# A change to a kernel

A Trainium2 kernel in Tile. Each change is traced through the code before it is run; then its result is given, and at the end why.

## The inputs

From the reference program:

~~~python
D_MODEL = 1024
BATCH = 1
SEQ = 256
DEPTH = 2
N_A = DEPTH // 2
N_B = DEPTH - N_A
D_FF = 2816
LRU_WIDTH = D_MODEL
LRU_BLOCKS = 4
LRU_BW = LRU_WIDTH // LRU_BLOCKS
CONV_W = 4
LRU_C = 8.0
N_HEADS = 16
HEAD_DIM = 64
D_ATTN = N_HEADS * HEAD_DIM
Q_BLOCK = 128
EPS = 1e-6
GRID_W = 64
CTX_LEN = 256
FOUR_GROUPS = 4
FOUR_GC = D_MODEL // 8
FOUR_WIDTH = FOUR_GROUPS * FOUR_GC
NA_HEADS = 8
NA_HEAD_DIM = D_MODEL // 16
NA_WIDTH = NA_HEADS * NA_HEAD_DIM
NA_WIN_ROWS = 8
NA_WIN_COLS = 16
POOL_SIZES = (2, 4, 8, 16)
POOL_GC = D_MODEL // len(POOL_SIZES)
MLP_HIDDEN = 4 * D_MODEL
N_MOD = 6
RMS_EPS = 1e-6
N_EVEN = (DEPTH + 1) // 2
N_ODD = DEPTH // 2
_drawn_inputs = setup_inputs
def setup_inputs(seed=0):
    out = dict(first_inputs(seed))
    for name, value in second_inputs(seed + 1).items():
        if name != "x":
            out[name + "_2"] = value
    return out
def setup_inputs(seed=0):
    import zlib
    import numpy as np
    out = dict(_drawn_inputs(seed))
    spreads = {}
    factors = {'ffn1_norm': 8.0,
     'mix_norm': 4.568,
     'a_b_r': 8.0,
     'a_b_i': 8.0,
     'kv_norm': 5.112,
     'k_norm': 8.0,
     'q_norm': 8.0,
     'ffn2_norm': 8.0,
     'norm1_g_2': 7.466,
     'norm2_g_2': 14.7,
     'q_norm_g_2': 24.853,
     'k_norm_g_2': 8.0,
     'rpb_2': 64.0,
     'pool_scale_2': 28.168}
    for name, (base, spread) in spreads.items():
        noise = np.random.default_rng([zlib.crc32(name.encode()), seed]).standard_normal(out[name].shape)
        drawn = base * np.exp(spread * noise) if base else spread * noise
        out[name] = __import__('jax').numpy.asarray(drawn.astype(out[name].dtype))
    for name, factor in factors.items():
        out[name] = (out[name] * factor).astype(out[name].dtype)
    return out
~~~

## The kernel

This version passes the check below. Parts that the changes do not touch are left out, as marked.

~~~python
from contextlib import ExitStack
import numpy as np
import concourse.bass as bass
import concourse.tile as tile
from concourse import mybir
F32 = mybir.dt.float32
F32R = mybir.dt.float32r
AF = mybir.ActivationFunctionType
ALU = mybir.AluOpType
AX = mybir.AxisListType
P = 128
S = 256
D = 1024
DFF = 2816
HID = 4096
EPS = 1e-6
BIG = 1e30
FLUSH_AT, FLUSH_T = 4, 6
ACT, SHORT, ACC = 32, 7, 2
SHORT_LIVED = frozenset(("gs", "junk", "mn", "mr", "mv", "n", "on", "p", "pT", "q", "rp", "s", "sg", "sq", "st", "wT", "y"))
PIECE = 1024
STEPS, STEP_GROUP = ((2, 1), (3, 1)), 3
TICKS = (0, 3)
WARM, SETUP = 15, 2
STICK_LAG, EVEN_LAG = (3, 6), (3, 6)
STICK_LOAD, STICK_PART = (8, 9, 15, 16), (14, 15, 16, 17)
STICK_Q, STICK_N = (None, None), ((0, 2), (0, 1))
EVEN_LOAD, EVEN_PART = (6, 8, 10, 12), (14, 15, 16, 17)
EVEN_F = (0, 2, 5, 6, 7, 8)
def _chunks(n):
    out = []
    c = 0
    while c < n:
        w = min(512, n - c)
        out.append((c, w))
        c += w
    return out
def _groups(rows, w):
    kt, per = rows // P, 2048 // w
    return [(k, min(per, kt - k)) for k in range(0, kt, per)]
def _pack_tile(w, k0, nk, c0, wd):
    return w[k0 * P : (k0 + nk) * P, c0 : c0 + wd].reshape(nk, P, wd).transpose(1, 0, 2).reshape(P, nk * wd)
def _plan(rows, cols):
    off, plan = 0, []
    for c0, wd in _chunks(cols):
        parts = []
        for k0, nk in _groups(rows, wd):
            parts.append((k0, nk, off))
            off += P * nk * wd
        plan.append((c0, wd, parts))
    return plan, off
def _pack(w):
    plan, total = _plan(*w.shape)
    out = np.empty(total, w.dtype)
    for c0, wd, parts in plan:
        for k0, nk, off in parts:
            out[off : off + P * nk * wd] = _pack_tile(w, k0, nk, c0, wd).reshape(-1)
    return out
def _col(v):
    return np.asarray(v).reshape(-1, P).T
def _turned(x):
    return np.ascontiguousarray(x.T.reshape(4, 2, P, S).transpose(0, 2, 1, 3).reshape(4 * P, 2 * S))
_WEIGHTS = {}
# ... lines 64 to 77 left out
_VECS = {}
def _vec_table():
    names = []
    for l in range(2):
        names += [(f"ffn1_norm{l}", 8), (f"mix_norm{l}", 8), (f"ffn2_norm{l}", 8), (f"norm1{l}", 8), (f"norm2{l}", 8)]
        names += [(f"b_mod{l}", 48)]
    names += [("kv_norm", 8), ("conv_w", 32), ("conv_b", 8), ("b_r", 8), ("b_i", 8), ("lam", 8)]
    names += [("pool_scale", 8), ("k_norm", 1), ("q_norm", 1), ("k_norm2", 1), ("q_norm2", 1)]
    off = 0
    for n, w in names:
        _VECS[n] = (off, w)
        off += w
    return off
_NV = _vec_table()
def _layout(inputs):
# ... lines 93 to 96 left out
    for name, (src, l, _, _) in _WEIGHTS.items():
# ... lines 98 to 102 left out
    vec = np.zeros((P, _NV), np.float32)
    def put(name, cols):
        o, w = _VECS[name]
        vec[:, o : o + w] = cols
# ... lines 107 to 120 left out
    for name, src in (("k_norm", "k_norm"), ("q_norm", "q_norm"), ("k_norm2", "k_norm_g_2"), ("q_norm2", "q_norm_g_2")):
# ... lines 122 to 124 left out
    for name, src in (("wr", "a_w_r"), ("wi", "a_w_i")):
# ... lines 126 to 133 left out
    bias = np.empty((2, 64, 8, 6, 64), np.float32)
# ... lines 135 to 137 left out
    bias = bias.reshape(P, 2, 4, 384)
# ... lines 139 to 150 left out
    for gi, w in enumerate((2, 4, 8, 16)):
        lo, hi = np.clip(n - w // 2, 0, S), np.clip(n + w - w // 2, 0, S)
        for t in range(S):
            pool[gi, lo[t] : hi[t], t] = 1.0 / (hi[t] - lo[t])
            pool[gi, t, t] -= 1.0
    pool = pool.reshape(4, 2, P, S).transpose(2, 0, 1, 3).reshape(P, 8 * S)
# ... lines 157 to 159 left out
    return a
def v2(t):
    return t.rearrange("p (b n) -> p b n", b=2)
class _Kernel:
    def __init__(self, ctx, tc, dram, out, stop=None):
        self.tc, self.nc, self.dram, self.out, self.stop = tc, tc.nc, dram, out, stop
        pool = lambda name, bufs, **k: ctx.enter_context(tc.tile_pool(name=name, bufs=bufs, **k))
        self.const = pool("const", 1)
        self.raw_p = pool("raw", 4)
        self.hi_p = pool("hi", 4)
        self.lo_p = pool("lo", 4)
        self.act_p = pool("act", ACT)
        self.acc_p = pool("acc", ACC)
        self.sm_p = pool("sm", 6)
        self.ps = pool("ps", 6, space=bass.MemoryType.PSUM)
        self.pt = pool("pt", 2, space=bass.MemoryType.PSUM)
        self.background = []
        self.deferred = []
# ... lines 178 to 181 left out
    def vec(self, name, k=0, n=None):
        o, w = _VECS[name]
        return self.vecs[:, o + k : o + (w if n is None else k + n)]
    def slot(self, name, dtype=F32, shape=(P, 512)):
        tag, bufs = ("t", SHORT) if name in SHORT_LIVED else ("a", ACT)
        return self.act_p.tile(list(shape), dtype, tag=tag, name=name, bufs=bufs)
    def pair(self):
        return self.slot("ah", F32R), self.slot("al", F32R)
    def behind(self, ins):
        return self.tc.issue_after(ins.ins)
    def bank(self, name="mm"):
        return self.ps.tile([P, 512], F32, tag="mm", name=name)
    def tbank(self, name="tr"):
        return self.pt.tile([P, 512], F32, tag="tr", name=name)
    def split(self, src, hi, lo):
        nc = self.nc
        one = nc.scalar.activation(out=hi, in_=src, func=AF.Copy)
        return one, nc.vector.tensor_tensor(out=lo, in0=src, in1=hi.bitcast(F32), op=ALU.subtract)
    def raw_tile(self):
        return self.raw_p.tile([P, 2048], F32, tag="raw", name="raw")
    def raw(self, name, off, n):
        if (name, off) in self.early:
            return self.early.pop((name, off))
        t = self.raw_tile()
        self.nc.sync.dma_start(t[:, :n], self.dram[name][off : off + P * n].rearrange("(p n) -> p n", p=P))
        return t
    def wsplit(self, t, n, small):
        hi = self.hi_p.tile([P, 2048], F32R, tag="hi", name="hi")
        lo = self.lo_p.tile([P, 2048], F32R, tag="lo", name="lo")
        piece = 512 if small else PIECE
        for i in range(0, n, piece):
            sl = slice(i, min(n, i + piece))
            self.split(t[:, sl], hi[:, sl], lo[:, sl])
        return hi, lo
    def parts(self, name, parts, wd, pins=(), rider=None):
        out = []
        for k0, nk, off in parts:
            small = (name, off) in self.early
            raw = self.raw(name, off, nk * wd)
            with ExitStack() as stack:
                for ins in pins:
                    stack.enter_context(self.behind(ins))
                hi, lo = self.wsplit(raw, nk * wd, small)
            for j in range(nk):
                sl = slice(j * wd, (j + 1) * wd)
                out.append((k0 + j, hi[:, sl], lo[:, sl]))
                if rider is not None:
                    rider(k0 + j, raw[:, sl])
        return out
    def chunk(self, name, i, pins=(), rider=None):
        _, rows, cols = _WEIGHTS[name][1:]
        plan, _ = _plan(rows, cols)
        _, wd, parts = plan[i]
        return wd, self.parts(name, parts, wd, pins, rider)
    def shifted_chunk(self, name, i, sh):
        acc = self.acc_p.tile([P, 512], F32, tag="acc", name="acc")
        def rider(k, w):
            self.scaled_sum(acc, w, sh[:, k : k + 1], k == 0)
        return self.chunk(name, i, rider=rider), acc
    def scaled_sum(self, acc, w, s, first):
        if first:
            self.nc.vector.tensor_scalar(out=acc, in0=w, scalar1=s, scalar2=None, op0=ALU.mult)
        else:
            self.nc.vector.scalar_tensor_tensor(out=acc, in0=w, scalar=s, in1=acc, op0=ALU.mult, op1=ALU.add)
    def chunk_ff(self, name, part, c, pins=()):
        base = part * P * (D // P) * DFF
        c0, wd = _chunks(DFF)[c]
        parts = [(k0, nk, base + P * (D // P) * c0 + P * k0 * wd) for k0, nk in _groups(D, wd)]
        return wd, self.parts(name, parts, wd, pins)
    def mm_token(self, ps, a, t, w, first, last, lo=None):
        nc = self.nc
        k, wh, wl = w
        ah, al = a[k // 2]
        o = (k % 2) * S + t * P
        ah, al = ah[:, o : o + P], al[:, o : o + P]
        if lo != 1:
            nc.tensor.matmul(ps, lhsT=ah, rhs=wh, start=first, stop=False)
            nc.tensor.matmul(ps, lhsT=ah, rhs=wl, start=False, stop=False)
        if lo != 0:
            nc.tensor.matmul(ps, lhsT=al, rhs=wh, start=False, stop=last)
    def mm_turned(self, ps, a, b, w, first, last, lo=None):
        nc = self.nc
# ... lines 264 to 268 left out
        ps = ps[:, (b % 2) * S : (b % 2 + 1) * S]
        mm = lambda lhsT, rhs, start, stop: nc.tensor.matmul(ps, lhsT=lhsT, rhs=rhs, start=start, stop=stop, skip_group_check=True)
        if lo != 1:
            mm(wh, ah, first, False)
            mm(wl, ah, False, False)
        if lo != 0:
            mm(wh, al, False, last)
    def defer(self, fn):
        self.deferred.append(fn)
    def flush(self, n=None):
        todo, self.deferred = self.deferred[:n], self.deferred[len(self.deferred[:n]):]
        for fn in todo:
            fn()
    def stages(self, n, *fns, fill=None):
        fill = fill or {}
        for i in range(n + max(lag for _, lag in fns)):
            if i:
                self.flush()
            for fn, lag in reversed(fns):
                if 0 <= i - lag < n:
                    fn(i - lag)
            for fn in fill.get(i, ()):
                fn()
    def unit(self, a, t, chunk, name="mm"):
        wd, ws = chunk
        ps = self.bank(name)
        n = len(self.deferred)
        for i, w in enumerate(ws):
            if i == min(FLUSH_AT, len(ws) - 1):
                self.flush(n)
            self.mm_token(ps[:, :wd], a, t, w, i == 0, i == len(ws) - 1)
        return ps
    def lead_units(self, a, chunk, name="mm"):
        wd, ws = chunk
        ps = [self.bank(name), self.bank(name)]
        with ExitStack() as stack:
            for k2 in range(len(ws) // 2):
                if k2 == 2:
                    self.flush()
                for t in range(2):
                    if (k2, t) in STEPS:
                        self.step(stack)
                    two = ws[2 * k2 : 2 * k2 + 2]
                    for lo in range(2):
                        for w in two:
                            self.mm_token(ps[t][:, :wd], a, t, w, w[0] == 0, w[0] == len(ws) - 1, lo)
        return ps
    def turned(self, a, chunk, done, name="mm", lead=False):
        wd, ws = chunk
        nb = wd // S
        if lead:
            banks = [self.bank(name) for _ in range(nb)]
            with ExitStack() as stack:
                for k2 in range(len(ws) // 2):
                    if k2 >= 2:
                        self.flush()
                    for j in range(nb):
                        if (k2, j) in STEPS:
                            self.step(stack)
                        for b in range(2):
                            two = ws[2 * k2 : 2 * k2 + 2]
                            for lo in range(2):
                                for w in two:
                                    self.mm_turned(banks[j], a, 2 * j + b, w, w[0] == 0 and b == 0, w[0] == len(ws) - 1 and b == 1, lo)
            for j in range(nb):
                done(j, banks[j])
            return
        for j in range(nb):
            ps = self.bank(name)
            for b in range(2):
                n = len(self.deferred)
                for i, w in enumerate(ws):
                    if i == FLUSH_T:
                        self.flush(n)
                    self.mm_turned(ps, a, 2 * j + b, w, i == 0, i == len(ws) - 1)
            done(j, ps)
    def transpose4(self, src, n=4):
        ps = self.tbank()
        for j in range(n):
            self.nc.tensor.transpose(ps[:, j * P : (j + 1) * P], src[:, j * P : (j + 1) * P], self.ident)
        return ps
    def split_tr(self, src, dst, half, t):
        ps = self.transpose4(src)
        for j in range(2):
            if t == 0:
                dst[2 * half + j] = self.pair()
            tr = ps[:, j * S : (j + 1) * S].rearrange("p (b n) -> p b n", b=2)
            hi, lo = (v2(z)[:, :, t * P : (t + 1) * P] for z in dst[2 * half + j])
            self.split(tr, hi, lo)
    def squares(self, k2, src):
        sq = self.slot("sq")
        self.nc.scalar.activation(out=sq, in_=src, func=AF.Square)
        if k2 == 0:
            self.acc_sq = sq
        else:
            self.nc.gpsimd.tensor_tensor(out=self.acc_sq, in0=self.acc_sq, in1=sq, op=ALU.add)
    def fold(self, sq):
        self.nc.gpsimd.tensor_tensor(out=sq[:, 0:S], in0=sq[:, 0:S], in1=sq[:, S : 2 * S], op=ALU.add)
        return sq[:, 0:S]
    def rstd(self, parts, want, tag="rs"):
        nc = self.nc
        ps = self.tbank()
        for t in range(2):
            for i, sq in enumerate(parts):
                self.norm_mm = nc.tensor.matmul(
                    ps[:, t : t + 1], lhsT=sq[:, t * P : (t + 1) * P], rhs=self.ones[:, 0:1], start=i == 0, stop=i == len(parts) - 1
                )
        ms = self.sm_p.tile([P, 2], F32, tag="ms", name="ms")
        rs = self.sm_p.tile([P, 2], F32, tag=tag, name="rs")
        nc.vector.tensor_scalar(out=ms, in0=ps[:, 0:2], scalar1=1.0 / D, scalar2=EPS, op0=ALU.mult, op1=ALU.add)
        nc.gpsimd.tensor_tensor(out=rs, in0=ms, in1=self.mhalf[:, 0:2], op=ALU.pow)
        if not want:
            return rs, None
        diag = self.slot("diag")
        nc.vector.tensor_tensor(
            out=diag[:, 0:S].rearrange("p (t n) -> p t n", t=2), in0=self.ident.unsqueeze(1).to_broadcast([P, 2, P]),
            in1=rs.unsqueeze(2).to_broadcast([P, 2, P]), op=ALU.mult,
        )
        return rs, diag
    def spread(self, diag):
        ps = self.tbank()
        self.norm_mm = self.nc.tensor.matmul(ps[:, 0:S], lhsT=self.ones, rhs=diag[:, 0:S], start=True, stop=True)
        return ps[:, 0:S]
    def later_norm(self, parts, want, done, soon=False):
        def one():
            rs, diag = self.rstd(parts, want)
            if not want:
                done(rs, None)
                return
            def two():
                r = self.slot("R")
                ps = self.spread(diag)
                if soon:
                    done(rs, r[:, 0:S], ps)
                    return
                self.nc.scalar.activation(out=r[:, 0:S], in_=ps, func=AF.Copy)
                done(rs, r[:, 0:S])
            (self.steps.append if soon else self.defer)(two)
        (self.steps.append if soon else self.defer)(one)
    def step(self, stack):
        if self.steps:
            self.steps.pop(0)()
            stack.enter_context(self.behind(self.norm_mm))
    def gained(self, src, k2, gain, turn=False):
        nc = self.nc
        hi, lo = self.pair()
        for b in range(2):
            g = gain[:, 2 * k2 + b : 2 * k2 + b + 1]
            sl = slice(b * S, (b + 1) * S)
            s = src[:, sl][:, ::-1] if turn else src[:, sl]
            one = nc.scalar.activation(out=hi[:, sl], in_=s, func=AF.Copy, scale=g)
            two = nc.vector.scalar_tensor_tensor(
                out=lo[:, sl], in0=s, scalar=g, in1=hi[:, sl].bitcast(F32), op0=ALU.mult, op1=ALU.subtract
            )
        self.gains[k2] = (one, two)
        return hi, lo
    def set_norm(self, rs, r):
        self.rs, self.R = rs, r
    def prep(self, gain, k2, xT, want=True):
        xT[k2] = self.gained(self.x[k2], k2, self.vec(gain))
        self.squares(k2, self.x[k2])
        if k2 == 3:
            self.later_norm([self.fold(self.acc_sq)], want, self.set_norm)
    def load(self):
        nc = self.nc
        con = self.const.tile([P, 3 * P], F32, name="con")
        self.x = [self.const.tile([P, 512], F32, name=f"x{k}") for k in range(4)]
        self.vecs = self.const.tile([P, _NV], F32, name="vecs")
        self.ones = self.const.tile([P, P], F32, name="ones")
        nc.gpsimd.memset(self.ones, 1.0)
        self.mhalf = self.const.tile([P, 16], F32, name="mhalf")
        nc.scalar.activation(out=self.mhalf, in_=self.ones[:, 0:16], func=AF.Copy, scale=-0.5)
        warm = self.tbank()
        for _ in range(WARM):
            nc.tensor.matmul(warm[:, 0:P], lhsT=self.ones, rhs=self.ones, start=True, stop=True)
        nc.sync.dma_start(self.vecs, self.dram["vec"])
        first = [self.raw_tile() for _ in range(2)]
        for k in range(4):
            nc.sync.dma_start(self.x[k], self.dram["x"][k * P : (k + 1) * P])
            src = self.dram["f1a0"][(k // 2) * P * 2048 : (k // 2 + 1) * P * 2048].rearrange("(p n) -> p n", p=P)
            for i in range(2):
                sl = slice((k % 2) * 1024 + i * 512, (k % 2) * 1024 + (i + 1) * 512)
                nc.sync.dma_start(first[k // 2][:, sl], src[:, sl])
        for i in range(2):
            self.early["f1a0", i * P * 2048] = first[i]
# ... lines 454 to 457 left out
    def tick(self):
        if self.background:
            self.background.pop(0)()
    def residual(self, k2, ps, scale, blocks=(0, 1)):
        nc = self.nc
        x = self.x[k2]
        if isinstance(scale, float):
            nc.vector.scalar_tensor_tensor(out=x, in0=ps, scalar=scale, in1=x, op0=ALU.mult, op1=ALU.add)
            return
        for b in blocks:
            sl = slice(b * S, (b + 1) * S)
            nc.vector.scalar_tensor_tensor(
                out=x[:, sl], in0=ps[:, sl], scalar=scale[:, 2 * k2 + b : 2 * k2 + b + 1], in1=x[:, sl], op0=ALU.mult, op1=ALU.add
            )
    def by_token(self, out, ps, op=ALU.mult):
        self.nc.vector.tensor_tensor(out=v2(out), in0=v2(ps), in1=self.R.unsqueeze(1).to_broadcast([P, 2, S]), op=op)
    def ffn(self, a_name, b_name, xT, after, before=None, inject=None, first=False):
        nc = self.nc
        nch = len(_chunks(DFF))
        hT, s_ = [None] * (DFF // S), {}
        def gate_done(c, j, ps):
            s = s_[j] = self.slot("gs")
            self.by_token(s, ps)
            nc.scalar.activation(out=s, in_=s, func=AF.Silu)
            nc.gpsimd.tensor_tensor(out=v2(s), in0=v2(s), in1=self.R.unsqueeze(1).to_broadcast([P, 2, S]), op=ALU.mult)
        def up_done(c, j, ps):
            s = s_.pop(j)
            nc.vector.tensor_tensor(out=s, in0=ps, in1=s, op=ALU.mult)
            hi, lo = hT[2 * c + j] = self.pair()
            self.split(s, hi, lo)
        for c in range(nch):
            gate = self.chunk_ff(a_name, 0, c)
            if c == 0 and first:
                self.nc.sync.dma_start(self.con, self.dram["con"])
            if c == SETUP and first:
                self.setup()
            if c > 0:
                self.tick()
            self.turned(xT, gate, lambda j, ps: gate_done(c, j, ps), "g", lead=c == 0)
            if c == 0 and before is not None:
                before()
            up = self.chunk_ff(a_name, 1, c)
            self.turned(xT, up, lambda j, ps: up_done(c, j, ps), "u")
            if (c in TICKS and not first) or (c >= 3 and first):
                self.tick()
            if c == 0 and inject is not None:
                self.flush()
                inject()
        self.gemm2(b_name, hT, 0.5, after)
    def gemm2(self, name, aT, scale, after, pins=(), end=None):
        _, rows, cols = _WEIGHTS[name][1:]
        plan, _ = _plan(rows, cols)
        np_ = len(plan[0][2])
        marks = self.marks[-2:]
# ... lines 512 to 514 left out
        for h in range(2):
            _, wd, parts = plan[h]
            banks, tiles = [None, None], {}
            for i, j in order:
                n = len(self.deferred)
                if i == 0:
                    banks[j] = [self.bank("o") for _ in range(2 if end and h and j else 1)]
                if i not in tiles:
                    tiles[i] = self.parts(name, parts[i : i + 1], wd, pins if pins and (h, i) == (0, 1) else marks[h : h + 1] if np_ <= 2 else ())
                own = len(banks[j]) > 1
                for b in range(2):
                    for w in tiles[i]:
                        self.mm_turned(
                            banks[j][b * own], aT, 2 * j + b, w, w[0] == 0 and (own or b == 0), w[0] == rows // P - 1 and (own or b == 1)
                        )
                    if own and i == np_ - 1:
                        self.residual(2 * h + j, banks[j][b], scale, (b,))
                        end(2 * h + j, b)
                if np_ > 2 and step % 4 == 3:
                    self.tick()
                step += 1
                self.flush(n)
                if i == np_ - 1 and not own:
                    self.residual(2 * h + j, banks[j][0], scale)
                    after(2 * h + j)
    def gemm2_parts(self, name, aT, scale, after):
        _, rows, cols = _WEIGHTS[name][1:]
        plan, _ = _plan(rows, cols)
        tiles = {}
        def load(h, i, pins=()):
            _, wd, parts = plan[h]
            tiles[h, i] = self.parts(name, parts[i : i + 1], wd, pins)
        def part(h, i, j):
            n = len(self.deferred)
            ps = self.bank("o")
            if (h, i) not in tiles:
                load(h, i)
# ... lines 552 to 560 left out
    def decay_rate(self):
        nc = self.nc
        t = lambda n: self.const.tile([P, 8], F32, name=n)
# ... lines 564 to 571 left out
        nc.vector.reciprocal(out=den, in_=den)
# ... lines 573 to 583 left out
    def const_raw(self, name, n, width):
        per = 2048 // width
        out = []
        for i in range(0, n, per):
            m = min(per, n - i)
            t = self.raw_p.tile([P, 2048], F32, tag="raw", name=name)
            self.nc.sync.dma_start(t[:, : m * width], self.dram[name][:, i * width : (i + m) * width])
            out += [t[:, j * width : (j + 1) * width] for j in range(m)]
        return out
# ... lines 593 to 616 left out
        def gate_done(c, j, ps):
            self.by_token(gT[2 * c + j], ps)
# ... lines 619 to 662 left out
        aT = [None] * 4
        def gated():
            self.flush()
            with self.behind(i3):
                for b in range(4):
                    nc.scalar.activation(out=gT[b], in_=gT[b], func=AF.Gelu_apprx_tanh)
            for b in range(4):
                y = self.slot("y")
                nc.gpsimd.tensor_tensor(out=y, in0=gT[b], in1=rec[b], op=ALU.mult)
                aT[b] = self.pair()
                self.gated = self.split(y, *aT[b])
        self.context_gemm(gated)
        self.gemm2("wout", aT, 1.0, after, self.gated[1:])
    def head_scale(self, ps, rs, r):
        nc = self.nc
        sq = self.slot("sq")
        mark = nc.scalar.activation(out=sq, in_=ps, func=AF.Square, scale=1.0 if rs is None else rs)
        nc.vector.tensor_reduce(out=r, in_=sq.rearrange("p (h d) -> p h d", h=8), axis=AX.X, op=ALU.add)
        nc.gpsimd.tensor_scalar(out=r, in0=r, scalar1=1.0 / 64, scalar2=EPS, op0=ALU.mult, op1=ALU.add)
        nc.gpsimd.tensor_tensor(out=r, in0=r, in1=self.mhalf[:, 0:8], op=ALU.pow)
        if rs is not None:
            nc.gpsimd.tensor_scalar(out=r, in0=r, scalar1=rs, scalar2=None, op0=ALU.mult)
        return mark
    def heads_out(self, n, gain, dst, t):
        def later():
            tr = self.transpose4(n)
            for j in range(2):
                self.nc.scalar.activation(
                    out=dst[j].rearrange("p (c n) -> p c n", c=2)[:, :, t * P : (t + 1) * P],
                    in_=tr[:, j * 256 : (j + 1) * 256].rearrange("p (c n) -> p c n", c=2), func=AF.Copy, scale=gain,
                )
        return later
    def head_norm(self, ps, rs, gain, dst, t, put=None):
        put = put or (lambda i, fn: self.defer(fn))
        r = self.sm_p.tile([P, 8], F32, tag="hr", name="hr")
        mark = self.head_scale(ps, rs, r)
        def later():
            n = self.slot("n")
            self.nc.vector.tensor_tensor(
                out=n.rearrange("p (h d) -> p h d", h=8), in0=ps.rearrange("p (h d) -> p h d", h=8),
                in1=r.unsqueeze(2).to_broadcast([P, 8, 64]), op=ALU.mult,
            )
            put(1, self.heads_out(n, gain, dst, t))
        put(0, later)
        return mark
    def kv_prep(self):
        self.kv_aT = [self.gained(self.x[k2], k2, self.vec("kv_norm"), True) for k2 in range(4)]
        rs = self.rs
        def turn():
            ps = self.tbank()
            self.nc.tensor.matmul(ps[:, 0:2], lhsT=self.flip, rhs=rs, start=True, stop=True)
            self.kv_rs = self.sm_p.tile([P, 2], F32, tag="rsr", name="rsr", bufs=1)
            self.nc.vector.tensor_copy(out=self.kv_rs, in_=ps[:, 0:2])
        self.defer(turn)
# ... lines 717 to 732 left out
        pin = [None, None]
        fill = {}
        at = lambda step, fn: fill.setdefault(step, []).append(fn)
        def q_done(c, t, ps):
            put = (lambda i, fn: at(STICK_N[t][i], fn)) if c else None
            self.marks.append(self.head_norm(ps, self.rs[:, t : t + 1], self.qgain, qT[2 * c : 2 * c + 2], t, put))
        for t, ps in enumerate(self.lead_units(xT, self.chunk("wq", 0))):
# ... lines 740 to 742 left out
        aT = [None] * 4
        o, p_, wt = {}, {}, {}
        flat = lambda a: a.rearrange("p b n -> p (b n)")
        def scores(h):
            pair, base = h // 2, 64 * (h % 2)
            rows = slice(base, base + 64)
            q = qT[pair // 2][rows, (pair % 2) * S : (pair % 2 + 1) * S]
            k = self.kT[pair // 2][rows, (pair % 2) * S : (pair % 2 + 1) * S]
            z = self.bank("z")
            nc.tensor.matmul(z[:, 0:S], lhsT=self.mask[:, 0:P], rhs=self.mask[:, P : 3 * P], start=True, stop=False, skip_group_check=True)
            nc.tensor.matmul(z[:, 0:P], lhsT=q[:, 0:P], rhs=k[:, P:S], start=False, stop=False, skip_group_check=True)
            nc.tensor.matmul(z[:, P : 3 * P], lhsT=q[:, P:S], rhs=k, start=False, stop=True, skip_group_check=True)
            p, st, sg = self.stay[h % len(self.stay)], self.slot("st", F32, (P, 3, 129)), self.slot("sg", F32, (P, 3, P))
            z3 = z[:, 0:384].rearrange("p (b n) -> p b n", b=3)
            nc.scalar.activation(out=p[:, :, 1:129], in_=z3, func=AF.Sigmoid, scale=-1.0)
            pin[1] = nc.scalar.activation(out=sg, in_=z3, func=AF.Sigmoid)
            pin[0] = nc.vector.tensor_tensor_scan(
                out=flat(st), data0=flat(p), data1=flat(self.fresh), initial=0.0, op0=ALU.mult, op1=ALU.add
            )
            nc.gpsimd.tensor_tensor(out=sg, in0=sg, in1=st[:, :, 0:128], op=ALU.mult)
            p_[h] = flat(sg)
        def turn(h):
            tr = self.transpose4(p_.pop(h), 3)
            wt[h] = self.slot("wT", F32, (P, 384))
            if h % 2:
                nc.scalar.activation(out=wt[h], in_=tr[:, 0:384], func=AF.Copy)
            else:
                nc.vector.tensor_copy(out=wt[h], in_=tr[:, 0:384])
        def weigh(h):
            k2, b, base = h // 4, (h // 2) % 2, 64 * (h % 2)
            if h % 4 == 0:
                o[0] = self.bank("o")
            w3 = wt.pop(h).rearrange("p (b n) -> p b n", b=3)
            v = [self.v[r][h // 8][:, (h % 8) * 64 : (h % 8 + 1) * 64] for r in range(2)]
            ps = o[0][base : base + 64, b * S : (b + 1) * S]
            nc.tensor.matmul(v2(ps), lhsT=v[1], rhs=w3[:, 0:3:2], start=True, stop=False, skip_group_check=True)
            nc.tensor.matmul(ps[:, P:S], lhsT=v[0], rhs=w3[:, 1], start=False, stop=True, skip_group_check=True)
            if h % 4 == 3:
                aT[k2] = self.pair()
                self.split(o[0], *aT[k2])
# ... lines 783 to 801 left out
    def mod_pieces(self, l):
        nc = self.nc
        pieces = []
        def piece(n):
            w = self.raw(f"mod{l}", n * P * 2 * D, 2 * D)
            def product(out, b, c0, c1, s, col):
                nc.vector.tensor_tensor_reduce(
                    out=out, in0=w[:, b * D + c0 : b * D + c1], in1=s[:, c0:c1], scale=1.0, scalar=0.0, op0=ALU.mult, op1=ALU.add,
                    accum_out=col[:, 2 * n + b : 2 * n + b + 1],
                )
            for b in range(2):
                if l == 0 and n < 8:
                    for i in range(2):
                        product(self.slot("junk"), b, i * D // 2, (i + 1) * D // 2, self.silu_x, self.modx[i])
                product(w[:, b * D : (b + 1) * D], b, 0, D, self.silu_c, self.mod[l])
        for n in range(24):
            pieces.append(lambda n=n: piece(n))
            if l == 0 and n == 7:
                pieces += [lambda: (self.ctx_gain(), self.context_prep()), self.context_turn]
        pieces.append(lambda: self.mod_done(l))
        return pieces
    def ctx_gain(self):
        x, half = self.modx
        self.nc.gpsimd.tensor_tensor(out=x, in0=x, in1=half, op=ALU.add)
        self.nc.gpsimd.tensor_tensor(out=x, in0=x, in1=self.vec("b_mod0", 0, 16), op=ALU.add)
        self.nc.gpsimd.tensor_scalar(out=self.Gx, in0=x[:, 8:16], scalar1=1.0, scalar2=None, op0=ALU.add)
        self.nc.gpsimd.tensor_tensor(out=self.Gx, in0=self.Gx, in1=self.vec("norm10"), op=ALU.mult)
    def mod_done(self, l):
        nc = self.nc
        m = self.mod[l]
        nc.gpsimd.tensor_tensor(out=m, in0=m, in1=self.vec(f"b_mod{l}"), op=ALU.add)
        for i in range(2):
            g = self.G[l][i]
            nc.gpsimd.tensor_scalar(out=g, in0=m[:, 24 * i + 8 : 24 * i + 16], scalar1=1.0, scalar2=None, op0=ALU.add)
            nc.gpsimd.tensor_tensor(out=g, in0=g, in1=self.vec(f"norm{i + 1}{l}"), op=ALU.mult)
        if l:
            nc.gpsimd.tensor_tensor(out=m[:, 16:24], in0=m[:, 16:24], in1=self.vec("pool_scale"), op=ALU.mult)
    def modulated(self, n, k2, G, sh):
        nc = self.nc
        hi, lo = self.pair()
        v = self.slot("mv")
        for b in range(2):
            sl, k = slice(b * S, (b + 1) * S), slice(2 * k2 + b, 2 * k2 + b + 1)
            self.last = nc.scalar.activation(out=hi[:, sl], in_=n[:, sl], func=AF.Identity, scale=G[:, k], bias=sh[:, k])
            nc.vector.tensor_scalar(out=v[:, sl], in0=n[:, sl], scalar1=G[:, k], scalar2=sh[:, k], op0=ALU.mult, op1=ALU.add)
        nc.vector.tensor_tensor(out=lo, in0=v, in1=hi.bitcast(F32), op=ALU.subtract)
        return hi, lo
    def scaled(self, r, G, sh):
        nc = self.nc
        hi, lo = self.pair()
        v = self.slot("mv")
        for b in range(2):
            sl, k = slice(b * S, (b + 1) * S), slice(b, b + 1)
            nc.vector.scalar_tensor_tensor(out=v[:, sl], in0=self.x[0][:, sl], scalar=G[:, k], in1=r, op0=ALU.mult, op1=ALU.mult)
            nc.scalar.activation(out=hi[:, sl], in_=v[:, sl], func=AF.Identity, bias=sh[:, k])
        for b in range(2):
            sl, k = slice(b * S, (b + 1) * S), slice(b, b + 1)
            nc.vector.scalar_tensor_tensor(
                out=lo[:, sl], in0=v[:, sl], scalar=sh[:, k], in1=hi[:, sl].bitcast(F32), op0=ALU.add, op1=ALU.subtract
            )
        return hi, lo
    def prep_mod(self, l, which, k2, ops):
        nc = self.nc
        G, sh = self.G[l][which], self.mod[l][:, 24 * which : 24 * which + 8]
        ops[0][k2] = self.gained(self.x[k2], k2, G)
        if k2 < 3:
            self.squares(k2, self.x[k2])
            if k2 == 2:
                self.sq3 = self.fold(self.acc_sq)
            return
        sq = self.slot("sq")
        nc.scalar.activation(out=sq, in_=self.x[3], func=AF.Square)
        def done(rs, r, ps):
            self.set_norm(rs, r)
            ops[1][0] = self.scaled(ps, G, sh)
            nc.scalar.activation(out=r, in_=ps, func=AF.Copy)
            def rest():
                for k in range(1, 4):
                    n = self.slot("mn")
                    nc.gpsimd.tensor_tensor(out=v2(n), in0=v2(self.x[k]), in1=r.unsqueeze(1).to_broadcast([P, 2, S]), op=ALU.mult)
                    ops[1][k] = self.modulated(n, k, G, sh)
                    self.marks.append(self.last)
            if (which, l) == (0, 0):
                self.rest = rest
            else:
                rest()
        self.later_norm([self.sq3, sq[:, 0:S], sq[:, S : 2 * S]], True, done, True)
    def mlp(self, l, ops, after, end=None):
        nc = self.nc
        hT = [None] * (HID // S)
        a, b = f"m1{l}", f"m2{l}"
        def done(c, j, ps):
            r = self.slot("mr")
            nc.scalar.activation(out=r, in_=ps, func=AF.Relu)
            nc.vector.tensor_tensor(out=r, in0=ps, in1=r, op=ALU.mult)
            hT[2 * c + j] = self.pair()
            self.split(r, *hT[2 * c + j])
        def first_done(j, ps):
            s, r = self.slot("gs"), self.slot("mr")
            self.by_token(s, ps)
            for b in range(2):
                sl, col = slice(b * S, (b + 1) * S), shw[:, 2 * j + b : 2 * j + b + 1]
                nc.scalar.activation(out=r[:, sl], in_=s[:, sl], func=AF.Relu, bias=col)
                nc.vector.scalar_tensor_tensor(out=r[:, sl], in0=s[:, sl], scalar=col, in1=r[:, sl], op0=ALU.add, op1=ALU.mult)
            hT[j] = self.pair()
            self.split(r, *hT[j])
        ch, acc = self.shifted_chunk(a, 0, self.mod[l][:, 24:32])
        shw = self.sm_p.tile([P, 4], F32, tag="shw", name="shw", bufs=1)
        self.defer(
            lambda: nc.vector.tensor_reduce(
                out=shw, in_=self.transpose4(acc).rearrange("p (b k) -> p b k", b=4), axis=AX.X, op=ALU.add
            )
        )
        self.turned(ops[0], ch, first_done, lead=True)
        for c in range(1, 8):
            ch = self.chunk(a, c, self.gains[2] if c == 1 else self.marks[-2:-1] if c == 2 else ())
            if c >= 2:
                self.tick()
# ... lines 920 to 924 left out
    def context_prep(self):
        nc = self.nc
        src = [self.slot("ctx") for _ in range(4)]
        for k in range(4):
            nc.sync.dma_start(src[k], self.dram["ctx"][k * P : (k + 1) * P])
            self.squares(k, src[k])
        self.ctx_n = src
        def done(rs, r):
            for n in src:
                nc.gpsimd.tensor_tensor(out=v2(n), in0=v2(n), in1=r.unsqueeze(1).to_broadcast([P, 2, S]), op=ALU.mult)
        self.later_norm([self.fold(self.acc_sq)], True, done)
    def context_turn(self):
        self.ctx_aT = [self.modulated(n, k, self.Gx, self.modx[0][:, 0:8]) for k, n in enumerate(self.ctx_n)]
    def context_gemm(self, between):
        nc = self.nc
        self.kx = [self.slot("kx") for _ in range(2)]
        self.vx = [self.slot("vx") for _ in range(2)]
        for c in (3, 2):
# ... lines 943 to 945 left out
            for t in range(2):
                ps = self.unit(self.ctx_aT, t, ch)
                if c == 2:
                    mark = self.head_norm(ps, None, self.vec("k_norm2"), self.kx, t)
                else:
                    mark = nc.scalar.activation(out=self.vx[t], in_=ps, func=AF.Copy)
            self.marks.append(mark)
    def even(self, ops, after):
        nc = self.nc
        f = [None, None]
        qT = [self.slot("q2") for _ in range(2)]
        kT = [self.slot("k2") for _ in range(2)]
        v = [self.slot("v2") for _ in range(2)]
        def evac(c, t, ps):
            if c == 0:
                nc.scalar.activation(out=f[t], in_=ps, func=AF.Copy)
            elif c == 1:
                self.head_norm(ps, None, self.qgain2, qT, t)
            elif c == 2:
                self.head_norm(ps, None, self.vec("k_norm2"), kT, t)
            else:
                nc.scalar.activation(out=v[t], in_=ps, func=AF.Copy)
        ch, acc = self.shifted_chunk("wie", 1, self.mod[0][:, 0:8])
        shw = self.slot("shw")
        def shift():
            ps = self.tbank()
            nc.tensor.matmul(ps, lhsT=self.ones, rhs=acc, start=True, stop=True)
            nc.scalar.activation(out=shw, in_=ps, func=AF.Copy)
        self.defer(shift)
        qs = []
        for t, ps in enumerate(self.lead_units(ops[0], ch)):
            q = self.slot("q")
            nc.vector.scalar_tensor_tensor(out=q, in0=ps, scalar=self.rs[:, t : t + 1], in1=shw, op0=ALU.mult, op1=ALU.add)
            qs.append(q)
        self.rest()
        for t in range(2):
            evac(1, t, qs[t])
        xT = ops[1]
        ch = self.chunk("wie", 2)
        for t, ps in enumerate(self.lead_units(xT, ch)):
            evac(2, t, ps)
        ch = self.chunk("wie", 3, self.marks[-1:])
        f_w = self.chunk("wie", 0)
        for t in range(2):
            evac(3, t, self.unit(xT, t, ch))
        bias = self.const_raw("rpb", 2, 1920)
        four = self.const_raw("dft", 1, 1792)[0]
        fn = [four[:, 0:512], four[:, 512:1024]]
        wf, fc = four[:, 1024:1536], four[:, 1536:1792]
        aT = [None] * 4
        o, l, pp, pt, pin = [None, None], [None, None], {}, {}, [None, None]
        def scores(i):
            t, h = divmod(i, 8)
            if h == 0:
                l[t] = self.sm_p.tile([P, 8], F32, tag=f"l{t}", name="l", bufs=1)
            pair, base = h // 2, 64 * (h % 2)
            rows, cols = slice(base, base + 64), slice((pair % 2) * S, (pair % 2 + 1) * S)
            q = qT[pair // 2][rows, cols][:, t * P : (t + 1) * P]
            sc = self.bank("sc")
            ks = (kT, self.kx) if h % 4 < 2 else (self.kx, kT)
            for n, kk in enumerate(ks):
                nc.tensor.matmul(sc[:, n * S : (n + 1) * S], lhsT=q, rhs=kk[pair // 2][rows, cols], start=True, stop=True)
            b0, b1 = ((0, 2), (1, 2), (2, 3), (2, 4))[h % 4]
            off = 0 if t else 128
            bz = bias[h // 4].rearrange("p (b n) -> p b n", b=5)[:, b0 : b1 + 1 : b1 - b0, off : off + 256]
            p = self.slot("p")
            m = self.sm_p.tile([P, 1], F32, tag="m", name="m")
            pin[0] = nc.vector.tensor_tensor_reduce(
                out=p.rearrange("p (b n) -> p b n", b=2), in0=sc.rearrange("p (b n) -> p b n", b=2), in1=bz, scale=-1.0, scalar=BIG,
                op0=ALU.add, op1=ALU.min, accum_out=m,
            )
            pin[1] = nc.scalar.activation(out=p, in_=p, func=AF.Exp, bias=m, scale=-1.0, accum_out=l[t][:, h : h + 1])
            pp[i] = p
        def turn(i):
            tr = self.transpose4(pp.pop(i))
            pt[i] = self.slot("pT")
            nc.scalar.activation(out=pt[i], in_=tr, func=AF.Copy)
        def weigh(i):
            t, h = divmod(i, 8)
            if h == 0:
                o[t] = self.bank("o")
            pT = pt.pop(i)
            vs = (v[0], v[1], self.vx[0], self.vx[1])
            for i, vv in enumerate(vs if h % 4 < 2 else vs[2:] + vs[:2]):
                nc.tensor.matmul(
                    o[t][:, h * 64 : (h + 1) * 64], lhsT=pT[:, i * P : (i + 1) * P], rhs=vv[:, h * 64 : (h + 1) * 64], start=i == 0, stop=i == 3
                )
            if h == 7:
                nc.vector.reciprocal(out=l[t], in_=l[t])
                on = self.slot("on")
                nc.vector.tensor_tensor(
                    out=on.rearrange("p (h d) -> p h d", h=8), in0=o[t].rearrange("p (h d) -> p h d", h=8),
                    in1=l[t].unsqueeze(2).to_broadcast([P, 8, 64]), op=ALU.mult,
                )
                self.defer(lambda: self.split_tr(on, aT, 1, t))
        cw, of = [], {}
        def f_unit(t):
            f[t] = self.slot("f")
            evac(0, t, self.unit(xT, t, f_w))
        def four_w():
            for i in range(2):
                ps = self.bank("cw")
                nc.tensor.matmul(ps, lhsT=fc[:, i * P : (i + 1) * P], rhs=wf, start=True, stop=True)
                t = self.slot("cw")
                nc.scalar.activation(out=t, in_=ps, func=AF.Copy)
                cw.append(t)
        def four_n(gr):
            g2, gg = divmod(gr, 2)
            if gg == 0:
                of[g2] = self.bank("of")
            ps = self.bank("fn")
            for t in range(2):
                nc.tensor.matmul(ps, lhsT=f[t][:, gr * P : (gr + 1) * P], rhs=fn[t], start=t == 0, stop=t == 1)
            a = self.slot("a")
            nc.vector.tensor_copy(out=a, in_=ps)
            def later():
                for i in range(2):
                    nc.tensor.matmul(
                        of[g2][:, gg * S : (gg + 1) * S], lhsT=cw[i][:, gr * P : (gr + 1) * P], rhs=a[:, i * S : (i + 1) * S], start=i == 0, stop=i == 1
                    )
                if gg == 0:
                    return
                aT[g2] = self.pair()
                self.split(of[g2], *aT[g2])
            self.defer(later)
        load, part = self.gemm2_parts("woe", aT, self.mod[0][:, 16:24], after)
        f_unit(0)
        fill = {}
        at = lambda step, fn: fill.setdefault(step, []).append(fn)
        at(EVEN_F[0], lambda: f_unit(1))
        at(EVEN_F[1], four_w)
        for gr in range(4):
            at(EVEN_F[2 + gr], lambda gr=gr: four_n(gr))
        for n in range(4):
            at(EVEN_LOAD[n], lambda n=n: load(n % 2, n // 2, list(pin)))
            at(EVEN_PART[n], lambda n=n: part(n // 2, 0, n % 2))
        self.stages(16, (scores, 0), (turn, EVEN_LAG[0]), (weigh, EVEN_LAG[1]), fill=fill)
        self.flush()
        for h in range(2):
            for j in range(2):
                part(h, 1, j)
    def odd_prep(self, k2, u):
        nc = self.nc
        u[k2] = self.slot("u")
        for b in range(2):
            sl, i = slice(b * S, (b + 1) * S), slice(2 * k2 + b, 2 * k2 + b + 1)
            nc.scalar.activation(out=u[k2][:, sl], in_=self.x[k2][:, sl], func=AF.Copy, scale=self.G[1][0][:, i])
        if k2 < 3:
            self.squares(k2, self.x[k2])
# ... lines 1095 to 1100 left out
        nc.vector.tensor_tensor(out=sq[:, 0:S], in0=sq[:, 0:S], in1=sq[:, S : 2 * S], op=ALU.add)
        self.later_norm([sq[:, 0:S]], False, self.set_norm, True)
    def odd(self, u, after):
        nc = self.nc
# ... lines 1105 to 1108 left out
        for i in range(2):
            acc = self.acc_p.tile([P, 512], F32, tag="acc", name="acc")
# ... lines 1111 to 1114 left out
            ps = self.tbank()
            nc.tensor.matmul(ps, lhsT=self.ones, rhs=acc, start=True, stop=True)
            nc.scalar.activation(out=shw[i], in_=ps, func=AF.Copy)
        with ExitStack() as stack:
            for gi in range(4):
                if gi == STEP_GROUP:
                    self.step(stack)
                ps = self.bank("z")
                for t in range(2):
                    for c in range(2):
                        nc.tensor.matmul(
                            ps[:, t * 256 : (t + 1) * 256], lhsT=u[gi][:, c * S + t * P : c * S + (t + 1) * P],
                            rhs=wp[gi][:, c * 256 : (c + 1) * 256], start=c == 0, stop=c == 1,
# ... lines 1128 to 1138 left out
        for gi in range(4):
            ps = self.bank("o")
            for b in range(2):
                for t in range(2):
                    nc.tensor.matmul(
                        ps[:, b * S : (b + 1) * S], lhsT=zs[gi][:, t * 256 + b * P : t * 256 + (b + 1) * P],
                        rhs=pm[gi][:, t * S : (t + 1) * S], start=t == 0, stop=t == 1,
# ... lines 1146 to 1148 left out
    def setup(self):
        nc = self.nc
        tl = lambda n, w: self.const.tile([P, w], F32, name=n)
        self.mod, self.modx = [tl("mod0", 48), tl("mod1", 48)], [tl(f"modx{i}", 16) for i in range(2)]
# ... lines 1153 to 1158 left out
        c = self.const.tile([P, 2 * D], F32, name="c")
# ... lines 1160 to 1162 left out
        self.fresh = self.const.tile([P, 3, 129], F32, name="fresh")
# ... lines 1164 to 1166 left out
        for i in range(3):
            p = self.const.tile([P, 3, 129], F32, name=f"stay{i}")
# ... lines 1169 to 1171 left out
        self.mask = self.const.tile([P, 3 * P], F32R, name="mask")
# ... lines 1173 to 1175 left out
    def run(self):
# ... lines 1177 to 1182 left out
        first = [
            ("ffn1_0", lambda xT, after: self.ffn("f1a0", "f1b0", xT, after, first=True), "mix_norm0", True),
            ("mix_0", lambda xT, after: self.rglru(xT, after), "ffn2_norm0", True),
            ("ffn2_0", lambda xT, after: self.ffn("f2a0", "f2b0", xT, after), "ffn1_norm1", True),
            ("ffn1_1", lambda xT, after: self.ffn("f1a1", "f1b1", xT, after, self.kv_prep, self.kv_gemm), "mix_norm1", False),
            ("mix_1", lambda xT, after: self.stick(xT, after), "ffn2_norm1", True),
            ("ffn2_1", lambda xT, after: self.ffn("f2a1", "f2b1", xT, after), None, None),
        ]
        two = lambda: (new(), new())
        for name, phase, gain, want in first:
            b = new() if gain is not None else two()
            if name == stop:
                phase(a, self.emit)
                return
            if gain is not None:
                phase(a, lambda k2: self.prep(gain, k2, b, want))
            else:
                phase(a, lambda k2: self.prep_mod(0, 0, k2, b))
            a = b
        b = two()
        self.even(a, self.emit if stop == "m0" else lambda k2: self.prep_mod(0, 1, k2, b))
        if stop == "m0":
            return
        a, b = b, new()
        self.mlp(0, a, self.emit if stop == "out0" else lambda k2: self.odd_prep(k2, b))
        if stop == "out0":
            return
        a, b = b, two()
        self.odd(a, self.emit if stop == "m1" else lambda k2: self.prep_mod(1, 1, k2, b))
        if stop == "m1":
            return
        self.mlp(1, b, self.emit, self.emit)
    def emit(self, k2, b=None):
        sl = slice(0, 2 * S) if b is None else slice(b * S, (b + 1) * S)
        self.nc.sync.dma_start(self.out[k2 * P : (k2 + 1) * P, sl], self.x[k2][:, sl])
def _build(arrays, stop=None):
    import concourse.bacc as bacc
    nc = bacc.Bacc("TRN2", target_bir_lowering=False, num_devices=1)
    dram = {n: nc.dram_tensor(f"in_{n}_dram", a.shape, mybir.dt.from_np(a.dtype), kind="ExternalInput").ap() for n, a in arrays.items()}
    out = nc.dram_tensor("out_0_dram", (4 * P, 2 * S), F32, kind="ExternalOutput").ap()
    with tile.TileContext(nc, schedule_with_timeline_sim=True) as tc, ExitStack() as ctx:
        _Kernel(ctx, tc, dram, out, stop).run()
    return nc
def kernel(**inputs):
    from concourse.bass_utils import run_bass_kernel_spmd
    arrays = _layout(inputs)
    nc = _build(arrays)
    r = run_bass_kernel_spmd(nc, [{f"in_{n}_dram": a for n, a in arrays.items()}], core_ids=[0])
    return r.results[0]["out_0_dram"].reshape(4, P, 2, S).transpose(3, 0, 2, 1).reshape(1, S, D)
~~~

## The check

Each version is built for the chip and then run in the instruction-level simulator with its race detector on. The run must end, and the outputs must be finite and agree with the reference within bounds. A version can fail by a data race, a semaphore race, a deadlock, NaN or inf, wrong values, a read of memory that it has not written, or a refusal by the build. The simulator fills memory that was never written with NaN and refuses most reads of bytes that still belong to an earlier tile. Tile gives a tile its slot at its first write; tiles of one tag take their slots in the order in which the code first writes them, while other ready work may be reordered; a deadlock over slots is found when the kernel is built. The race detector takes semaphore waits and drains, with what follows from them, as order. Queue order serves between TensorE's matmuls and transposes, except in the row-tile case below; on another engine it does not order a compute instruction's write after an earlier compute instruction's read, whatever the distance. It also counts as data races, when nothing orders them, two engines on one PSUM bank and 32-partition quadrant, reads included; two matmuls from different row tiles of one tiling mode into one bank and quadrant; and two Pool instructions in which different Q7 cores both read or both write the same 16 partitions, the cores being counted from each operand's start partition. A wait on an engine's compute instruction covers its earlier compute instructions. Most reads of SBUF or PSUM bytes last written under another tensor's name are refused, padding included.

## Change 1, to the kernel above

~~~diff
--- before.py
+++ after.py
@@ -993,11 +993,9 @@
         fn = [four[:, 0:512], four[:, 512:1024]]
         wf, fc = four[:, 1024:1536], four[:, 1536:1792]
         aT = [None] * 4
-        o, l, pp, pt, pin = [None, None], [None, None], {}, {}, [None, None]
+        o, pp, pt, pin = [None], {}, {}, [None, None]
         def scores(i):
-            t, h = divmod(i, 8)
-            if h == 0:
-                l[t] = self.sm_p.tile([P, 8], F32, tag=f"l{t}", name="l", bufs=1)
+            h, t = divmod(i, 2)
             pair, base = h // 2, 64 * (h % 2)
             rows, cols = slice(base, base + 64), slice((pair % 2) * S, (pair % 2 + 1) * S)
             q = qT[pair // 2][rows, cols][:, t * P : (t + 1) * P]
@@ -1009,35 +1007,31 @@
             off = 0 if t else 128
             bz = bias[h // 4].rearrange("p (b n) -> p b n", b=5)[:, b0 : b1 + 1 : b1 - b0, off : off + 256]
             p = self.slot("p")
-            m = self.sm_p.tile([P, 1], F32, tag="m", name="m")
+            m, l = (self.sm_p.tile([P, 1], F32, tag=n, name=n) for n in ("m", "l"))
             pin[0] = nc.vector.tensor_tensor_reduce(
                 out=p.rearrange("p (b n) -> p b n", b=2), in0=sc.rearrange("p (b n) -> p b n", b=2), in1=bz, scale=-1.0, scalar=BIG,
                 op0=ALU.add, op1=ALU.min, accum_out=m,
             )
-            pin[1] = nc.scalar.activation(out=p, in_=p, func=AF.Exp, bias=m, scale=-1.0, accum_out=l[t][:, h : h + 1])
+            pin[1] = nc.scalar.activation(out=p, in_=p, func=AF.Exp, bias=m, scale=-1.0, accum_out=l)
+            nc.gpsimd.tensor_scalar(out=p, in0=p, scalar1=l, scalar2=None, op0=ALU.divide)
             pp[i] = p
         def turn(i):
             tr = self.transpose4(pp.pop(i))
             pt[i] = self.slot("pT")
             nc.scalar.activation(out=pt[i], in_=tr, func=AF.Copy)
         def weigh(i):
-            t, h = divmod(i, 8)
-            if h == 0:
-                o[t] = self.bank("o")
-            pT = pt.pop(i)
+            h, t = divmod(i, 2)
+            k2, b, base = 2 + h // 4, (h // 2) % 2, 64 * (h % 2)
+            if i % 8 == 0:
+                o[0] = self.bank("o")
+            pT, cols = pt.pop(i), b * S + t * P
+            ps = o[0][base : base + 64, cols : cols + P]
             vs = (v[0], v[1], self.vx[0], self.vx[1])
             for i, vv in enumerate(vs if h % 4 < 2 else vs[2:] + vs[:2]):
-                nc.tensor.matmul(
-                    o[t][:, h * 64 : (h + 1) * 64], lhsT=pT[:, i * P : (i + 1) * P], rhs=vv[:, h * 64 : (h + 1) * 64], start=i == 0, stop=i == 3
-                )
-            if h == 7:
-                nc.vector.reciprocal(out=l[t], in_=l[t])
-                on = self.slot("on")
-                nc.vector.tensor_tensor(
-                    out=on.rearrange("p (h d) -> p h d", h=8), in0=o[t].rearrange("p (h d) -> p h d", h=8),
-                    in1=l[t].unsqueeze(2).to_broadcast([P, 8, 64]), op=ALU.mult,
-                )
-                self.defer(lambda: self.split_tr(on, aT, 1, t))
+                nc.tensor.matmul(ps, lhsT=vv[:, h * 64 : (h + 1) * 64], rhs=pT[:, i * P : (i + 1) * P], start=i == 0, stop=i == 3, skip_group_check=True)
+            if h % 4 == 3 and t:
+                aT[k2] = self.pair()
+                self.split(o[0], *aT[k2])
         cw, of = [], {}
         def f_unit(t):
             f[t] = self.slot("f")
~~~

### Trace

1. The hunks in order.
 - Hunk 1: `o` shrinks to one entry and the list `l` goes. `scores` takes `h, t = divmod(i, 2)`, so the heads are outer and the query halves inner. The tags `l0` and `l1` (sm pool, bufs=1) go.
 - Hunk 2: `m` and a new `l`, both [P,1], come from `sm_p` (6 slots per tag). Exp accumulates into `l`, and a Pool `tensor_scalar` divides `p` by `l` in place.
 - Hunk 2, further down: `weigh` swaps operands, with `lhsT=vv` (64 columns) and `rhs=pT` (128 columns), into a 64x128 piece of bank `o[0]`. The reciprocal, the `on` tile and the deferred `split_tr` go. At `h % 4 == 3 and t` a pair is made and the bank is split into it.

2. Index map of the scores. i=0 gives h=0, t=0; i=1 gives h=0, t=1; i=7 gives h=3, t=1; i=15 gives h=7, t=1. All sixteen (h,t) occur once. `q`, `off = 0 if t else 128`, `bias[h // 4]`, `b0, b1` and `ks` depend only on h and t, so each score tile holds what it held before, in another order. The list `bias` has two entries and h//4 is 0 or 1.

3. The generator `(self.sm_p.tile([P, 1], F32, tag=n, name=n) for n in ("m", "l"))` has its own `n`, and yields two tiles. Who writes `l` before the divide reads it? `accum_out=l` on the Exp, over all 128 partitions. The old code also gave this accumulator output memory that nothing had preset (`l[t][:, h : h + 1]`), and the Trainium skill's ScalarE table page describes it as the sum of the results along the free dim. `l` is read only by the divide that follows, so its slot frees with each step. Growth is four small tiles; no sum is needed.

4. Is the divide legal? `out=p, in0=p, scalar1=l`: all are SBUF and F32, so the skill's rule that GpSimd cannot reach PSUM is kept. A per-partition scalar on Pool appears already in `head_scale` (`scalar1=rs`), and Pool runs `ALU.pow` there. The Trainium skill does not list which ALU operations Pool takes, so `ALU.divide` there remains a small unknown. In place, input and output name the same elements at the same partitions, all from partition 0, so each Q7 core keeps its own 16.

5. Order around the divide: Exp on ScalarE writes `p` and `l`, Pool reads both and writes `p`, and TensorE in `transpose4(pp.pop(i))` reads `p`. Three engines are involved, and every handover is a tile dependency that Tile turns into a semaphore. Does the transpose use the divided value? `turn(i)` is issued three steps later in the code and reads the same tile, so it depends on Pool's write. The neighbouring Pool divide works on a different `p` slot, and a reused slot waits for its release.

6. Values of the divide: `m` is the minimum of the negated sum and Exp gets scale -1 and bias m, so the largest exponent is 0 and l is at least 1. No division by zero arises. Each row of `p` is one query, and `l` is per partition, hence per query: the same normalisation as the old multiply by 1/l after the value product, by linearity.

7. The product. `transpose4` gives block i as [128 keys, 128 queries]. New: `vv` slice [128 keys, 64] as lhsT and `pT` block as rhs give [64 features, 128 queries]; `ps` is 64 partitions by 128 columns. Shapes agree, K is 128, N is 128. The key-block order (`vs`) still pairs with `ks`.

8. Placement against the old layout. Old: `on` column h*64 was transposed in 128-column blocks; block 2j+b went to `dst[2 * half + j]` with half=1, column b*S+t*P. Head h lies in block h//2, so j=h//4, b=(h//2)%2, partition 64*(h%2). New: `k2, b, base = 2 + h // 4, (h // 2) % 2, 64 * (h % 2)` and `cols = b * S + t * P`. For h=5, t=1: k2=3, b=0, base=64, columns 128 to 255; the old way gives the same.

9. The bank. `i % 8 == 0` opens it at i=0 and i=8. The pieces for h=0..3 and t=0,1 are partitions 0-63 or 64-127 by four column blocks, eight pieces of 64x128, which cover 128x512 exactly. So the split reads no unwritten element.

10. Does a later `start` spoil an earlier piece? The skill's PSUM page says `first_mm` clears bits over the bank and the written quadrants, not data. h=0,t=1 clears the bits of quadrants 0 and 1, but the four matmuls of h=0,t=0 are already issued and complete in order. No group is left open across another group's start. `skip_group_check=True` covers the group check, as in `stick`.

11. Row tiles: all these matmuls have K=128, and the column tile differs only by base. So no two row tiles meet in `o[0]`. The `sc` matmuls alternate bases 0 and 64 by head but use their own banks; reuse waits for the VectorE read.

12. The inner loop rebinds `i`. Is `i` used after it? The closing test uses `h` and `t`, and `pt.pop(i)` and `i % 8` come before. Closed.

13. The split: `self.split(o[0], *aT[k2])`. ScalarE reads the bank into hi, and VectorE reads the bank and hi; the hi dependence orders the second read after the first, so the two engines are not on the bank together. Both wait for the last matmul.

14. When is `aT` ready? weigh(7) is at step 13 and weigh(15) at step 21, the last of `range(16 + 6)`. The parts at steps 14 to 17 call `part(n // 2, 0, n % 2)`: with width 512, `_groups` gives four k per part, so part 0 covers k=0..3, which is aT[0] and aT[1]. aT[2] and aT[3] are needed only in `part(h, 1, j)`, after `self.flush()`. Part of `gemm2_parts` is left out; its list is passed by reference before and after alike.

15. Slots. The mm banks for `o` are first written at the same steps as before (weigh 0 and weigh 8) and released at weigh 7 and 15, also as before. Tag `t`: at most three pT plus about three or four p, with `on` gone, against 7. Tag `a`: aT[2] comes one step earlier (13, not 14) and aT[3] later (21, not 14); no other `a` tile falls between, and what stays live there (q2, k2, v2, kx, vx) is the same. Raw pool: bias tile 0 now frees after i=7 instead of i=11. `pin` still holds real instructions by step 6. No cycle appears.

16. Weighing: no fault found. The riskiest new access is the packing of eight start-flagged groups into one bank; each group's four matmuls follow one another, and the clear touches bits only. The remaining doubt is Pool's `ALU.divide`. The forecast is that the version will pass.

Verdict before the run: it passes the check (chance of passing: 88 in 100).

### Result

The version was refused by the build.

~~~text
AssertionError: tensor_scalar on nc.gpsimd: op0=divide and op1=bypass must each be one of bypass, add, subtract, mult, max, min, is_equal, is_gt, is_ge, is_le, is_lt, the Pool engine's TENSOR_SCALAR op set (neuron-cc: NCC_IXCG966 "Instruction engine check failed (Pool)"; a bit-vector op pair is a Vector-engine-only form there, NCC_IBIR766). not_equal and the bit-vector ops run on nc.vector.tensor_scalar; divide, pow, mod and abs_max on neither engine's tensor_scalar
  line 1197, in run: self.even(a, self.emit if stop == "m0" else lambda k2: self.prep_mod(0, 1, k2, b))
  line 1076, in even: self.stages(16, (scores, 0), (turn, EVEN_LAG[0]), (weigh, EVEN_LAG[1]), fill=fill)
  line 289, in stages: fn(i - lag)
  line 1016, in scores: nc.gpsimd.tensor_scalar(out=p, in0=p, scalar1=l, scalar2=None, op0=ALU.divide)
~~~

## Trying a fix

Step 4 left Pool's `ALU.divide` as a small unknown; the message settles it. The build's first assertion is on `op0=divide` in the line that change 1 added to `scores`: Pool's TENSOR_SCALAR set lacks divide, and the message rules it out on VectorE's `tensor_scalar` too, so moving the line there would not help. The `ALU.pow` that step 4 cites runs through `tensor_tensor`, so it was no precedent. The repair can supply 1/l per query before `transpose4` reads `p`. The deleted code already took `nc.vector.reciprocal` of `l`; restoring it on the [P, 1] tile leaves Pool a `mult`, which is in the set and which `head_scale` uses with a per-partition scalar. The other printed Pool `tensor_scalar` calls use only mult and add.

~~~diff
--- before.py
+++ after.py
@@ -1014,5 +1014,6 @@
             )
             pin[1] = nc.scalar.activation(out=p, in_=p, func=AF.Exp, bias=m, scale=-1.0, accum_out=l)
-            nc.gpsimd.tensor_scalar(out=p, in0=p, scalar1=l, scalar2=None, op0=ALU.divide)
+            nc.vector.reciprocal(out=l, in_=l)
+            nc.gpsimd.tensor_scalar(out=p, in0=p, scalar1=l, scalar2=None, op0=ALU.mult)
             pp[i] = p
         def turn(i):
~~~

`mult` is in the printed set, and l is at least 1, so its reciprocal is finite. The chain Exp, reciprocal, multiply, transpose consists of tile dependencies, so Tile orders it. The patch adds one VectorE instruction per step and no tile. What could still show is the change's own growth: six `l` slots in place of `l0` and `l1`, with left-out lines hiding the SBUF total. The value products and their packing looked sound, so passing is likely. Chance of passing: 88 in 100.

The patched version passed the check.

The run confirms that the `reciprocal` and `mult` pair builds and passes. The six `l` slots, which the forecast held open because left-out lines hide the SBUF total, fit. It tests neither line alone, and the patched version was not run on a chip. The patch cures the fault for the check and keeps the change's new head order and packing. It gives up only the single-instruction divide: VectorE now stands between Exp and Pool.

## Why change 1 failed

The deciding rule is the build's, as its message prints it: each operation of a `tensor_scalar` must be in the set that this instruction has on its engine. The call is refused as it is issued, so `scores(0)`, at lag 0, already reaches it, and no schedule, slot or value matters.

Before the change, the normalisation after the value product was a VectorE `reciprocal` of `l[t]` and a `tensor_tensor` with `op=ALU.mult`, so no divide was issued.

On a chip. The build refuses this version, so no program exists and nothing reaches a chip.

The trace in hindsight. Step 4 went wrong. It asked the right question of the right line and left it open: "so `ALU.divide` there remains a small unknown". Step 16 then let that unknown count for little and forecast a pass. Pow in a `tensor_tensor` was taken as support, although the message bars pow, too, from both engines' `tensor_scalar`.

The printed code gave a hint. In the first kernel the power takes its exponent from a constant tile, `in1=self.mhalf[:, 0:8]`, and no printed instruction uses divide. The exact set is not printed in the code; it is a rule of the build.

Step 15 holds: with `EVEN_LAG = (3, 6)`, weigh(7) falls at step 13 in the old order too, but there the deferred `split_tr` made both `aT` pairs at the flush of step 14. The bank packing of steps 9 and 10 stands in the patched version, which passed.

To carry over. When a change adds a `tensor_scalar`, check `op0` and `op1` against the operations that this instruction takes on its engine; an operation seen in a `tensor_tensor` there, such as pow on Pool, is no evidence for it.
